# A change to a kernel

A Trainium2 kernel in Tile. Each change is traced through the code before it is run; then its result is given, and at the end why.

## The inputs

From the reference program:

~~~python
D_MODEL = 1024
BATCH = 1
SEQ = 2048
DEPTH = 1
HEAD_DIM = 64
NSA_HEADS = 8
NSA_KV_HEADS = 2
NSA_WIDTH = NSA_HEADS * HEAD_DIM
KV_WIDTH = NSA_KV_HEADS * HEAD_DIM
CONV_CH = D_MODEL - NSA_WIDTH
CMP_LEN = 32
CMP_STRIDE = 16
CMP_HIDDEN = 4 * HEAD_DIM
SLC_BLOCK = 64
SLC_TOPN = 8
WINDOW = 512
Q_BLOCK = 128
CONV_WIDTH = 31
FFN_HIDDEN = -(-8 * D_MODEL // (3 * 256)) * 256
ROPE_THETA = 10000.0
EPS = 1e-6
NEG = -1e30
FORCE = 1e6
IN_WIDTH = NSA_WIDTH + 6 * KV_WIDTH + 3 * NSA_HEADS + 2 * CONV_CH
kernel_name = "hymba_nsa_conformer_conv_hybrid"
_drawn_inputs = setup_inputs
def setup_inputs(seed: int = 0) -> dict:
    key = jax.random.key(seed)
    ks = jax.random.split(key, 24)
    f32 = jnp.float32
    L = DEPTH
    def nrm(k, shape, scale):
        return jax.random.normal(k, shape, f32) * scale
    def gain(k, n):
        return 1.0 + 0.02 * jax.random.normal(k, (L, n), f32)
    return {
        "x": jax.random.normal(ks[0], (BATCH, SEQ, D_MODEL), f32),
        "attn_norm_g": gain(ks[1], D_MODEL),
        "w_in": nrm(ks[2], (L, D_MODEL, IN_WIDTH), D_MODEL ** -0.5),
        "q_norm_g": gain(ks[3], HEAD_DIM),
        "k_norm_cmp_g": gain(ks[4], HEAD_DIM),
        "k_norm_slc_g": gain(ks[5], HEAD_DIM),
        "k_norm_win_g": gain(ks[6], HEAD_DIM),
        "cmp_pe_k": nrm(ks[7], (L, CMP_LEN, HEAD_DIM), 0.1),
        "cmp_w1_k": nrm(ks[8], (L, CMP_LEN * HEAD_DIM, CMP_HIDDEN), (CMP_LEN * HEAD_DIM) ** -0.5),
        "cmp_w2_k": nrm(ks[9], (L, CMP_HIDDEN, HEAD_DIM), CMP_HIDDEN ** -0.5),
        "cmp_pe_v": nrm(ks[10], (L, CMP_LEN, HEAD_DIM), 0.1),
        "cmp_w1_v": nrm(ks[11], (L, CMP_LEN * HEAD_DIM, CMP_HIDDEN), (CMP_LEN * HEAD_DIM) ** -0.5),
        "cmp_w2_v": nrm(ks[12], (L, CMP_HIDDEN, HEAD_DIM), CMP_HIDDEN ** -0.5),
        "conv_dw_w": nrm(ks[13], (L, CONV_WIDTH, 1, CONV_CH), CONV_WIDTH ** -0.5),
        "conv_dw_b": nrm(ks[14], (L, CONV_CH), 0.02),
        "conv_ln_g": gain(ks[15], CONV_CH),
        "conv_ln_b": nrm(ks[16], (L, CONV_CH), 0.02),
        "out_norm_nsa_g": gain(ks[17], NSA_WIDTH),
        "out_norm_conv_g": gain(ks[18], CONV_CH),
        "w_out": nrm(ks[19], (L, D_MODEL, D_MODEL), D_MODEL ** -0.5),
        "ffn_norm_g": gain(ks[20], D_MODEL),
        "w_gate_up": nrm(ks[21], (L, D_MODEL, 2 * FFN_HIDDEN), D_MODEL ** -0.5),
        "w_down": nrm(ks[22], (L, FFN_HIDDEN, D_MODEL), FFN_HIDDEN ** -0.5),
    }
def setup_inputs(seed=0):
    import zlib
    import numpy as np
    out = dict(_drawn_inputs(seed))
    spreads = {}
    factors = {'q_norm_g': 2.868,
     'k_norm_cmp_g': 3.542,
     'k_norm_slc_g': 8.0,
     'k_norm_win_g': 8.0,
     'conv_dw_b': 2.843,
     'conv_ln_g': 4.39,
     'conv_ln_b': 5.233,
     'out_norm_nsa_g': 5.599,
     'out_norm_conv_g': 5.543,
     'ffn_norm_g': 5.303}
    for name, (base, spread) in spreads.items():
        noise = np.random.default_rng([zlib.crc32(name.encode()), seed]).standard_normal(out[name].shape)
        drawn = base * np.exp(spread * noise) if base else spread * noise
        out[name] = __import__('jax').numpy.asarray(drawn.astype(out[name].dtype))
    for name, factor in factors.items():
        out[name] = (out[name] * factor).astype(out[name].dtype)
    return out
~~~

## The kernel

This version passes the check below. Parts that the changes do not touch are left out, as marked.

~~~python
import math
from contextlib import ExitStack
import concourse.bass as bass
import concourse.tile as tile
from concourse import mybir
from concourse.masks import make_identity
F32 = mybir.dt.float32
F32R = mybir.dt.float32r
F16 = mybir.dt.float16
BF16 = mybir.dt.bfloat16
AF = mybir.ActivationFunctionType
ALU = mybir.AluOpType
AX = mybir.AxisListType
PSUM = bass.MemoryType.PSUM
DRAM = bass.MemoryType.DRAM
D = 1024
T = 2048
KT = D // 128
NT = T // 128
HD = 64
# ... lines 21 to 23 left out
CW = 31
EPS = 1e-6
NEGM = -65504.0
BIGC = 16384.0
PSC = 64.0
VTOP = 512.0
KAUG = 100
RING = 8
HIP = 2000
RAWC = 1
TAILP = 200
# ... lines 35 to 46 stand in the diff
                if "A" in phases:
                    self.sa = pa1.enter_context(tc.tile_pool(name="sbA1", bufs=1, side="right"))
                    with ExitStack() as pa2:
                        tails = self.phase_A(pa2)
                pb = ctx.enter_context(ExitStack())
                if "B" in phases:
                    self.open_B(pb)
                with tc.high_priority(-TAILP):
                    for t in tails:
                        self.conv_tail(*t)
            with ExitStack() as pc:
# ... lines 58 to 61 left out
                elif "C" in phases:
                    with tc.tile_pool(name="psP", bufs=1, space=PSUM) as pp:
                        self.xp = (pp, "x", 2)
                        for b in range(NT):
                            for _ in self.project(b):
                                pass
            pb.close()
            if "C" in phases:
                with ExitStack() as pf:
                    self.ffn(pf)
            self.end()
    def end(self):
        pass
    def scratch(self):
# ... lines 76 to 82 stand in the diff
        nc.vector.tensor_copy(self.id16, self.id32)
        self.idm = c.tile([128, 128], F16, name="idm")
        nc.vector.tensor_scalar(self.idm, self.id32, BIGC, None, op0=ALU.mult)
        self.mhalf = c.tile([128, 32], F32, name="mhalf")
# ... lines 87 to 130 stand in the diff
        return bass.AP(tensor=ap.tensor, offset=ap.offset, ap=[[0, 128], [1, n]])
    def rsq(self, out, in_, mul, add):
        nc = self.nc
        nc.gpsimd.tensor_scalar(out, in_, mul, add, op0=ALU.mult, op1=ALU.add)
        n = out.shape[-1]
        nc.gpsimd.tensor_tensor(out, out, self.mhalf[:out.shape[0], :n], op=ALU.pow)
    def split_w(self, pool, src, nk, n, tag, bufs, gain=None, rbufs=2):
        nc = self.nc
        hi = pool.tile([128, nk, n], F32R, name=f"{tag}h", tag=f"{tag}h", bufs=bufs)
        lo = pool.tile([128, nk, n], F32R, name=f"{tag}l", tag=f"{tag}l", bufs=bufs)
        step = max(1, min(nk, 1120 // n))
        for k in range(0, nk, step):
            ks = slice(k, min(nk, k + step))
            m = ks.stop - k
            raw = pool.tile([128, step * n], F32, name="raw", tag="raw", bufs=rbufs)
            rv = raw[:, :m * n].rearrange("p (k c) -> p k c", c=n)
            for s, a, b in src:
                nc.sync.dma_start(rv[:, :, a:b], s[:, ks, :])
            if gain is None:
                nc.scalar.activation(hi[:, ks, :], rv, AF.Copy)
                nc.gpsimd.tensor_tensor(lo[:, ks, :], rv, hi[:, ks, :].bitcast(F32), op=ALU.subtract)
            else:
                nc.scalar.activation(hi[:, k, :], rv[:, 0, :], AF.Copy, scale=gain(k))
                nc.vector.scalar_tensor_tensor(lo[:, k, :], rv[:, 0, :], gain(k), hi[:, k, :].bitcast(F32),
                                               op0=ALU.mult, op1=ALU.subtract)
        return hi, lo
    def mm3(self, ps, ah, al, bh, bl, kts, first=True, last=True):
        nc = self.nc
        n = len(kts)
# ... lines 160 to 166 stand in the diff
        nc.sync.dma_start(x, src)
        sq = pool.tile([128, D], BF16, name="sq", tag="sq", bufs=1)
        ss = pool.tile([128, 1], F32, name="ss", tag="ss", bufs=4)
        nc.scalar.activation(sq, x, AF.Square, accum_out=ss)
        rs = pool.tile([128, 1], F32, name="rs", tag="rs", bufs=4)
# ... lines 172 to 180 stand in the diff
            g = self.vec[:, gcols[k]:gcols[k] + 1]
# ... lines 182 to 187 stand in the diff
        sa = self.sa
        ps = ctx.enter_context(tc.tile_pool(name="psA", bufs=1, space=PSUM))
# ... lines 190 to 250 stand in the diff
                        for par in range(2):
                            o = kct[par * 64:(par + 1) * 64, kv * 2 + g, :, q0:q0 + 32]
                            i_ = v[g * 64:(g + 1) * 64, par]
                            if par:
# ... lines 255 to 287 stand in the diff
        return pool.tile(shape, F32, name="x", tag=tag, bufs=bufs)
    def conv_tail(self, tt, parts, lng, lnb):
        nc, sb = self.nc, self.sa
        tp = self.xtile([128, 512])
        for j in range(4):
            nc.tensor.transpose(tp[:, j * 128:(j + 1) * 128], parts[j], self.id32)
        z = sb.tile([128, 512], F32, name="z", tag="z", bufs=2)
        nc.scalar.activation(z, tp, AF.Copy)
        st = sb.tile([128, 6], F32, name="st", tag="st", bufs=2)
        nc.vector.bn_stats(st, z)
        mv = sb.tile([128, 2], F32, name="mv", tag="mv", bufs=2)
        nc.vector.bn_aggr(mv, st)
        rs = sb.tile([128, 1], F32, name="rs1", tag="rs1", bufs=2)
        self.rsq(rs, mv[:, 1:2], 1.0, EPS)
        nc.vector.tensor_scalar(z, z, mv[:, 0:1], rs, op0=ALU.subtract, op1=ALU.mult)
        nc.vector.tensor_tensor(z, z, lng, op=ALU.mult)
        nc.vector.tensor_tensor(z, z, lnb, op=ALU.add)
        t = sb.tile([128, 512], F32, name="zt", tag="zt", bufs=1)
        nc.scalar.activation(t, z, AF.Tanh, scale=0.5)
        nc.vector.scalar_tensor_tensor(z, t, 1.0, z, op0=ALU.add, op1=ALU.mult)
        ss = sb.tile([128, 1], F32, name="ss1", tag="ss1", bufs=2)
        nc.scalar.activation(t, z, AF.Square, accum_out=ss)
# ... lines 310 to 338 stand in the diff
                         [xh[:, r].rearrange("p g n -> p (g n)") for r in range(NC)],
                         [xl[:, r].rearrange("p g n -> p (g n)") for r in range(NC)],
                         [(r, r) for r in range(NC)], first=q == 0, last=q == 16 // NC - 1)
        w2 = sb.tile([128, 2, HD], F32, name="cw2", tag="cw2", bufs=1)
# ... lines 343 to 353 stand in the diff
                nc.tensor.matmul(op[:, g, :], s2[hf][:, g * 128:(g + 1) * 128], w2[:, hf, :],
                                 start=(g == 0 and hf == 0), stop=(g == 1 and hf == 1), skip_group_check=True)
        y = sb.tile([128, 2, HD], F32, name="cy", tag="cy", bufs=1)
        nc.vector.tensor_scalar(y, op, 0.5, None, op0=ALU.mult)
        if kv == 0:
            cs = sb.tile([128, 2, HD], F32, name="ccs", tag="ccs", bufs=1)
            nc.sync.dma_start(cs, I["rope_cmp"])
            sq = sb.tile([128, 2, HD], F32, name="csq", tag="csq", bufs=1)
            nc.vector.tensor_tensor(sq, y, y, op=ALU.mult)
            ss = sb.tile([128, 2], F32, name="css", tag="css", bufs=1)
            nc.vector.tensor_reduce(ss, sq, axis=AX.X, op=ALU.add)
            self.rsq(ss, ss, 1.0 / HD, EPS)
            nc.vector.tensor_scalar(ss, ss, self.gsc[:, 3:4], None, op0=ALU.mult)
            nc.vector.tensor_tensor(y, y, ss[:, :, None].to_broadcast([128, 2, HD]), op=ALU.mult)
# ... lines 368 to 374 stand in the diff
                nc.vector.tensor_tensor(v[:, :, o], y[:, :, i_], cs[:, 1:2, o].to_broadcast([128, 2, 32]), op=ALU.mult)
            nc.vector.tensor_tensor(u, u, v, op=ALU.add)
            kn = sb.tile([128, 2, 2, HD], F16, name="ckn", tag="ckn", bufs=1)
            nc.vector.tensor_copy(kn, u[:, :, None, :].to_broadcast([128, 2, 2, HD]))
# ... lines 379 to 384 stand in the diff
                nc.tensor.transpose(tp[:, 1, g, :], kl[:, g].rearrange("p a d -> p (a d)"), self.id16)
            nc.vector.tensor_copy(self.kc1, tp[:, 0])
            nc.vector.tensor_copy(self.kc2, tp[:, 1])
        else:
            mx = sb.tile([128, 1], F32, name="cmx", tag="cmx", bufs=1)
            nc.vector.tensor_reduce(mx, y.rearrange("p g d -> p (g d)"), axis=AX.X, op=ALU.max,
                                    apply_absolute_value=True)
            sc = sb.tile([128, 1], F32, name="csc", tag="csc", bufs=1)
# ... lines 393 to 395 left out
            nc.vector.tensor_tensor(self.vc[:, :, 64:], y, self.vc[:, :, :64], op=ALU.subtract)
    def absscale(self, sc, inv, mx):
# ... lines 398 to 400 left out
        nc.vector.reciprocal(sc, inv)
    def open_B(self, ctx):
        nc, tc, I = self.nc, self.tc, self.I
        sb = self.sb = ctx.enter_context(tc.tile_pool(name="sbB", bufs=1, reuse_waits="tile"))
        self.ps = ctx.enter_context(tc.tile_pool(name="psB", bufs=1, space=PSUM, reuse_waits="tile"))
        self.xp = (self.ps, "x", 1)
        self.mk = sb.tile([128, 4 * 128 + 248], F16, name="mk")
        nc.sync.dma_start(self.mk, I["masks"])
        self.f12 = sb.tile([128, 12], F32, name="f12")
        for i, (a, b) in enumerate(((0, 8), (8, 10), (10, 12))):
            nc.vector.tensor_copy(self.f12[:, a:b], self.gsc[:, i:i + 1].to_broadcast([128, b - a]))
        mx = sb.tile([128, 2], F32, name="vmx")
        nc.vector.tensor_reduce(mx, self.vmax.rearrange("p t b -> p b t"), axis=AX.X, op=ALU.max)
# ... lines 414 to 418 left out
        nc.vector.tensor_scalar(self.nkc, self.kap[:, 2:3], -1.0, None, op0=ALU.mult)
        self.lns = sb.tile([128, 2], F32, name="lns")
        nc.vector.reciprocal(self.lns, self.kap[:, 0:2])
        nc.vector.tensor_scalar(self.lns, self.lns, math.log(PSC) / 16.0, None, op0=ALU.mult)
    def alloc_kv(self):
        nc, sb, I = self.nc, self.sb, self.I
        self.k1 = [sb.tile([128, 2, n * 128], F16, name=f"k1{i}") for i, n in enumerate((NT, RING))]
        self.k2 = [sb.tile([128, 2, n * 128], F16, name=f"k2{i}") for i, n in enumerate((NT, RING))]
        self.v = [sb.tile([128, n, 2, 130], F16, name=f"v{i}") for i, n in enumerate((NT, RING))]
        for b in range(2):
            for g in range(2):
                nc.sync.dma_start(self.k2[b][HD:KAUG, g, :], I["aug"][b][:, :self.k2[b].shape[2]])
# ... lines 431 to 433 left out
    def phase_B(self):
        self.r2 = {}
        sa = {i: self.prep0(i) for i in range(2)}
        st = {i: self.prep1(i, sa.pop(i)) for i in range(2)}
        sa[2] = self.prep0(2)
        self.prep2(0, st[0])
        for c in range(NT):
# ... lines 441 to 443 left out
            if c + 2 < NT:
                st[c + 2] = self.prep1(c + 2, sa.pop(c + 2))
            if c + 3 < NT:
                sa[c + 3] = self.prep0(c + 3)
            self.attend(c, st.pop(c), self.project(c - 1) if c and proj else None)
        if proj:
            for _ in self.project(NT - 1):
                pass
    def prep0(self, c):
        nc, sb, ps, I = self.nc, self.sb, self.ps, self.I
        t = lambda shape, dt, n, bufs=2: sb.tile(shape, dt, name=n, tag=n, bufs=bufs)
        cs = slice(c * 128, (c + 1) * 128)
        raw = t([128, 1048], F32, "raw", 1)
        nc.sync.dma_start(raw, self.qkv[c])
        rp = t([128, 2, HD], F32, "rp")
        nc.sync.dma_start(rp, I["rope_tok"][cs])
        r12 = raw[:, :768].rearrange("p (h d) -> p h d", d=HD)
        sq = t([128, 768], F32, "big", 2)
        nc.scalar.activation(sq, raw[:, :768], AF.Square)
        ss = t([128, 12], F32, "ss")
        nc.vector.tensor_reduce(ss, sq.rearrange("p (h d) -> p h d", d=HD), axis=AX.X, op=ALU.add)
# ... lines 465 to 468 left out
        nc.gpsimd.tensor_tensor(rg[:, :8], r12[:, :8], self.gq[:, 0:1, :].to_broadcast([128, 8, HD]), op=ALU.mult)
        nc.gpsimd.tensor_tensor(rg[:, 8:].rearrange("p (b g) d -> p b g d", b=2),
                                r12[:, 8:].rearrange("p (b g) d -> p b g d", b=2),
                                self.gq[:, 1:3, None, :].to_broadcast([128, 2, 2, HD]), op=ALU.mult)
        for a in range(2):
            o, i_ = slice(a * 32, a * 32 + 32), slice(32 - a * 32, 64 - a * 32)
            nc.vector.tensor_tensor(w[:, :, o], rg[:, :, i_], rp[:, 1:2, o].to_broadcast([128, 12, 32]), op=ALU.mult)
        nc.gpsimd.tensor_tensor(rg, rg, rp[:, 0:1, :].to_broadcast([128, 12, HD]), op=ALU.mult)
        eng = nc.gpsimd if c < EARLY else nc.vector
        eng.tensor_tensor(w, w, rg, op=ALU.add)
        eng.tensor_tensor(w, w, ss[:, :, None].to_broadcast([128, 12, HD]), op=ALU.mult)
        qn = t([128, 8, 2 * HD + 36], F16, "qn", 4)
        nc.scalar.activation(qn[:, :, HD:2 * HD], w[:, :8, :], AF.Copy)
        nc.vector.tensor_tensor(qn[:, :, :HD], w[:, :8, :], qn[:, :, HD:2 * HD], op=ALU.subtract)
        kn = t([128, 4, 2, HD], F16, "kn", 1)
        nc.scalar.activation(kn, w[:, 8:, None, :].to_broadcast([128, 4, 2, HD]), AF.Copy)
        kl = t([128, 4, HD], F16, "kl", 1)
        nc.vector.tensor_tensor(kl, w[:, 8:, :], kn[:, :, 0, :], op=ALU.subtract)
        pt = lambda dt, shape: ps.tile(shape, dt, name="pp", tag="pp", bufs=2)
# ... lines 488 to 491 left out
        nc.scalar.activation(r1, tq, AF.Copy)
        gw = t([128, 8, 3], F32, "gw", 4)
        nc.scalar.activation(gw, raw[:, 1024:1048].rearrange("p (h b) -> p h b", b=3), AF.Tanh, scale=0.5)
        nc.vector.tensor_scalar(gw, gw, 0.5, 0.5, op0=ALU.mult, op1=ALU.add)
# ... lines 496 to 502 left out
        for b in range(2):
            ks = slice(self.slot(b, c) * 128, (self.slot(b, c) + 1) * 128)
            nc.scalar.activation(self.k1[b][:, :, ks], tk[:, 2 * b:2 * b + 2, :], AF.Copy)
            nc.vector.tensor_copy(self.k2[b][:HD, :, ks], tk[:HD, 4 + 2 * b:6 + 2 * b, :])
        for b in range(2):
# ... lines 508 to 510 left out
            nc.scalar.activation(vh, vr, AF.Copy, scale=self.vsc[:, b:b + 1])
            nc.vector.scalar_tensor_tensor(vt[:, :, 65:129], vr, self.vsc[:, b:b + 1], vh,
                                           op0=ALU.mult, op1=ALU.subtract)
        return r1, qn, gw
    def prep1(self, c, st):
        nc, sb, ps, I = self.nc, self.sb, self.ps, self.I
        t = lambda shape, dt, n, bufs=2: sb.tile(shape, dt, name=n, tag=n, bufs=bufs)
        pt = lambda dt, shape: ps.tile(shape, dt, name="pp", tag="pp", bufs=2)
        cs = slice(c * 128, (c + 1) * 128)
# ... lines 520 to 524 left out
        for g in range(2):
# ... lines 526 to 533 left out
            gs = slice(g * 4, g * 4 + 4)
            nc.vector.tensor_reduce(mxc[:, gs], sc, axis=AX.X, op=ALU.max)
            nc.vector.tensor_scalar(mxc[:, gs], mxc[:, gs], -1048576.0, self.nkc, op0=ALU.max, op1=ALU.mult)
            for h in range(4):
                nc.scalar.activation(e[:, g * 4 + h, :], sc[:, h, :], AF.Exp, bias=mxc[:, g * 4 + h:g * 4 + h + 1],
                                     scale=self.kap[:, 2:3], accum_out=sm[:, g * 4 + h:g * 4 + h + 1])
        rc = t([128, 8], F32, "rc")
        nc.vector.tensor_scalar(rc, sm, 1e-30, None, op0=ALU.max)
        nc.vector.reciprocal(rc, rc)
        sel = None
        if c >= 4:
            ip = t([128, 2, 129], F32, "ip", 1)
            nc.vector.memset(ip[:, :, 0:1], 0.0)
            for g in range(2):
                nc.vector.tensor_scalar(ip[:, g, 1:], e[:, g * 4, :], rc[:, g * 4:g * 4 + 1], None, op0=ALU.mult)
                for h in range(g * 4 + 1, g * 4 + 4):
                    nc.vector.scalar_tensor_tensor(ip[:, g, 1:], e[:, h, :], rc[:, h:h + 1], ip[:, g, 1:],
                                                   op0=ALU.mult, op1=ALU.add)
            f = t([128, 32], F32, "force")
            nc.sync.dma_start(f, I["force"][cs])
# ... lines 554 to 557 left out
            nc.vector.tensor_reduce(s1, b4[:, :, :, 0:3], axis=AX.X, op=ALU.add)
            nc.vector.tensor_tensor(s2, bm, b4[:, :, :, 3], op=ALU.add)
            nc.vector.scalar_tensor_tensor(s1, s2, 0.5, s1, op0=ALU.mult, op1=ALU.add)
            nc.vector.tensor_tensor(s1, s1, f[:, None, :].to_broadcast([128, 2, 32]), op=ALU.add)
# ... lines 562 to 569 left out
        for g in range(2):
            tp = pt(F32, [128, 4, 128])
            for h in range(4):
                nc.tensor.transpose(tp[:, h, :], e[:, g * 4 + h, :], self.id32)
            ph = t([128, 4, 128], F16, "ph", 1)
            nc.scalar.activation(ph, tp, AF.Copy)
            pl = t([128, 4, 128], F16, "pl", 1)
            nc.vector.tensor_tensor(pl, tp, ph, op=ALU.subtract)
# ... lines 578 to 584 left out
            nc.scalar.activation(oc, uc[:, :, 0, :], AF.Copy)
            nc.vector.tensor_tensor(oc, oc, uc[:, :, 1, :], op=ALU.add)
            nc.vector.tensor_tensor(o[:, g * 4:g * 4 + 4, :], oc,
                                    rc[:, g * 4:g * 4 + 4, None].to_broadcast([128, 4, HD]), op=ALU.mult)
        if sel is None:
# ... lines 590 to 594 left out
    def prep2(self, c, st):
        nc, sb, ps = self.nc, self.sb, self.ps
        t = lambda shape, dt, n, bufs=2: sb.tile(shape, dt, name=n, tag=n, bufs=bufs)
        pt = lambda dt, shape: ps.tile(shape, dt, name="pp", tag="pp", bufs=2)
        r1, qn, sel, gw, o = st
        mm = t([128, 8, 2], F32, "mm")
        for br in range(2):
# ... lines 602 to 605 left out
            while ka <= c:
# ... lines 607 to 609 left out
                runs.append((ka, kb))
                ka = kb
            for ka, kb in runs:
                n = kb - ka
                s0 = self.slot(br, ka) * 128
# ... lines 615 to 617 left out
                for h0 in range(0, 8, per):
                    mp = pt(F32, [128, per, n * 128])
                    first = True
                    for kt, base in ((c, 0), (c - 4, 128)):
                        if ka <= kt < kb and (base == 0 or br == 1):
                            o_ = (kt - ka) * 128
                            nc.tensor.matmul(mp[:, :, o_:o_ + 128], self.idm,
                                             self.mk[:, None, base:base + 128].to_broadcast([128, per, 128]),
                                             start=first, stop=False, skip_group_check=True)
                            first = False
                    for hh in range(per):
                        h = h0 + hh
                        nc.tensor.matmul(mp[:, hh, :], r1[:, h, :], self.k1[br][:, h // 4, s0:s0 + n * 128],
                                         start=first, stop=True, skip_group_check=True)
                        first = False
                    nc.vector.tensor_reduce(bx[:, h0:h0 + per, 2 * (ka - k0):2 * (kb - k0)],
                                            mp.rearrange("p h (b x) -> p h b x", x=64), axis=AX.X, op=ALU.max)
# ... lines 635 to 642 left out
        for br, b0 in ((0, 128), (1, 162)):
# ... lines 644 to 651 left out
    def attend(self, c, st, fill):
        nc, sb, ps = self.nc, self.sb, self.ps
# ... lines 654 to 662 left out
        def score(job):
            n = len(job)
            s = ps.tile([128, 4, 2, 128], F32, name="s", tag="s", bufs=2)
            for i, (br, g, h0, kt, first, last) in enumerate(job):
                ks = slice(self.slot(br, kt) * 128, (self.slot(br, kt) + 1) * 128)
# ... lines 668 to 720 left out
        of = o.rearrange("p h d -> p (h d)")
        z = t([128, 512], BF16, "zo", 1)
        ss = t([128, 1], F32, "sso")
        nc.scalar.activation(z, of, AF.Square, accum_out=ss)
        self.rsq(ss, ss, 1.0 / 512, EPS)
        nc.scalar.activation(of, of, AF.Copy, scale=ss)
        nc.sync.dma_start(self.mixa[c], of)
    def open_project(self, ctx):
        tc, I = self.tc, self.I
        sb = self.sc = ctx.enter_context(tc.tile_pool(name="sbC", bufs=1, side="right", reuse_waits="tile"))
        wo = I["w_out"].rearrange("o (k p) c -> p (o k) c", p=128)
        g0 = self.col["out_norm_nsa_g"]
        with tc.high_priority(-WOP):
            self.wo = self.split_w(sb, [(wo, 0, D)], KT, D, "wo", 1, lambda k: self.vec[:, g0 + k:g0 + k + 1], RAWC)
    def project(self, tt):
        nc, I, sb = self.nc, self.I, self.sc
        x = I["x"].rearrange("b (n p) d -> (b n) p d", p=128)
        m = sb.tile([128, D], F32, name="raw", tag="raw", bufs=RAWC)
        nc.sync.dma_start(m[:, :512], self.mixa[tt])
        nc.sync.dma_start(m[:, 512:D], self.mixc[tt])
        th = sb.tile([128, KT, 128], F32R, name="mth", tag="mth", bufs=1)
        tl = sb.tile([128, KT, 128], F32R, name="mtl", tag="mtl", bufs=1)
        for k0 in range(0, KT, 4):
            tp = self.xtile([128, 4, 128])
# ... lines 745 to 750 left out
        wh, wl = self.wo
# ... lines 752 to 766 left out
    def ffn(self, ctx):
        nc, tc, I = self.nc, self.tc, self.I
        sb = ctx.enter_context(tc.tile_pool(name="sbF", bufs=1, reuse_waits="tile"))
        ps = ctx.enter_context(tc.tile_pool(name="psF", bufs=1, space=PSUM, reuse_waits="tile"))
# ... lines 771 to 773 left out
        gcols = [self.col["ffn_norm_g"] + k for k in range(KT)]
        kk = [(k, k) for k in range(KT)]
# ... lines 776 to 778 left out
        for b in range(2):
            first = gate_w(0)
            xh, xl = [], []
            for h in range(2):
                xs = [self.load_norm(sb, self.hd[b * 8 + h * 4 + i], "fx", 4) for i in range(4)]
                th = sb.tile([128, KT, 512], F32R, name="fth", tag="fth", bufs=2)
                tl = sb.tile([128, KT, 512], F32R, name="ftl", tag="ftl", bufs=2)
# ... lines 786 to 793 left out
            def up(j):
                ah = sb.tile([128, 1024], F32R, name="ah", tag="ah", bufs=3)
                al = sb.tile([128, 1024], F32R, name="al", tag="al", bufs=3)
# ... lines 797 to 893 left out
~~~

## The check

Each version is built for the chip and then run in the instruction-level simulator with its race detector on. The run must end, and the outputs must be finite and agree with the reference within bounds. A version can fail by a data race, a semaphore race, a deadlock, NaN or inf, wrong values, a read of memory that it has not written, or a refusal by the build. The simulator fills memory that was never written with NaN and refuses most reads of bytes that still belong to an earlier tile. Tile gives a tile its slot at its first write; tiles of one tag take their slots in the order in which the code first writes them, while other ready work may be reordered; a deadlock over slots is found when the kernel is built. The race detector takes semaphore waits and drains, with what follows from them, as order. Queue order serves between TensorE's matmuls and transposes, except in the row-tile case below; on another engine it does not order a compute instruction's write after an earlier compute instruction's read, whatever the distance. It also counts as data races, when nothing orders them, two engines on one PSUM bank and 32-partition quadrant, reads included; two matmuls from different row tiles of one tiling mode into one bank and quadrant; and two Pool instructions in which different Q7 cores both read or both write the same 16 partitions, the cores being counted from each operand's start partition. A wait on an engine's compute instruction covers its earlier compute instructions. Most reads of SBUF or PSUM bytes last written under another tensor's name are refused, padding included.

## Change 1, to the kernel above

~~~diff
--- before.py
+++ after.py
@@ -35,12 +35,16 @@
 WOP = 800
 EARLY = 2
 LOWP = 3000
+PACE = 3600
+KCP = 1
+PTAPS = ((0, 0, 0, 0), (0, 0, 0, 0))
 class Body:
     def __init__(self, tc, I, out, phases="ABC"):
         self.tc, self.nc, self.I, self.out = tc, tc.nc, I, out
         with ExitStack() as ctx:
             self.c = ctx.enter_context(tc.tile_pool(name="const", bufs=1))
             self.dr = ctx.enter_context(tc.tile_pool(name="dram", bufs=1, space=DRAM))
+            self.taps, self.credit = [], 0
             self.consts()
             tails = []
             with ExitStack() as pa1:
@@ -76,7 +80,7 @@
         for name, w in (("qkv", 1048), ("mixa", 512), ("mixc", 512), ("hd", D)):
             setattr(self, name, [self.dr.tile([128, w], F32, name=f"{name}{i}") for i in range(NT)])
     def consts(self):
-        nc, c, I = self.nc, self.c, self.I
+        nc, c = self.nc, self.c
         self.id32 = c.tile([128, 128], F32, name="id32")
         make_identity(nc, self.id32)
         self.id16 = c.tile([128, 128], F16, name="id16")
@@ -87,44 +91,46 @@
         nc.vector.memset(self.mhalf, -0.5)
         self.vec = c.tile([128, 64], F32, name="vec")
         self.wdw = c.tile([128, CW, 4], F32, name="wdw")
-        with self.tc.tile_pool(name="ps0", bufs=1, space=PSUM) as ps, self.tc.tile_pool(name="sb0", bufs=1) as s0:
-            rows = s0.tile([64, 128], F32, name="rows")
-            at = 0
-            self.col = {}
-            for name, n in (("attn_norm_g", 8), ("ffn_norm_g", 8), ("out_norm_nsa_g", 4),
-                            ("out_norm_conv_g", 4), ("conv_dw_b", 4)):
-                nc.sync.dma_start(rows[at:at + n, :], I[name].rearrange("o (r p) -> (o r) p", p=128))
-                self.col[name] = at
-                at += n
-            for name in ("cmp_pe_k", "cmp_pe_v"):
-                nc.sync.dma_start(rows[at:at + 16, :], I[name].rearrange("o (i l) d -> (o i) (l d)", l=2))
-                self.col[name] = at
-                at += 16
-            taps = s0.tile([CW * 4, 128], F32, name="taps")
-            nc.sync.dma_start(taps, I["conv_dw_w"].rearrange("o w i (j p) -> (o w i j) p", p=128))
-            p0 = ps.tile([128, 512], F32, name="p0")
-            nc.tensor.transpose(p0[:, :at], rows[:at, :], self.id32[:at, :at])
-            nc.tensor.transpose(p0[:, 128:128 + CW * 4], taps, self.id32[:CW * 4, :CW * 4])
-            nc.vector.tensor_copy(self.vec[:, :at], p0[:, :at])
-            nc.vector.tensor_scalar(self.wdw.rearrange("p w j -> p (w j)"), p0[:, 128:128 + CW * 4],
-                                    0.5, None, op0=ALU.mult)
         self.vmax = c.tile([128, NT, 2], F32, name="vmax")
         self.kc1 = c.tile([128, 2, 128], F16, name="kc1")
         self.kc2 = c.tile([128, 2, 128], F16, name="kc2")
         self.vc = c.tile([128, 2, 128], F16, name="vc")
         self.vcs = c.tile([128, 1], F32, name="vcs")
+        self.gq = c.tile([128, 4, HD], F32, name="gq")
+        self.gmx = c.tile([128, 4], F32, name="gmx")
+        self.kap = c.tile([128, 3], F32, name="kap")
+        self.gsc = c.tile([128, 4], F32, name="gsc")
         self.scratch()
-        self.gq = c.tile([128, 4, HD], F32, name="gq")
+    def load_consts(self, s0, ps):
+        nc, I = self.nc, self.I
+        rows = s0.tile([64, 128], F32, name="rows", tag="cy")
+        at = 0
+        self.col = {}
+        for name, n in (("attn_norm_g", 8), ("ffn_norm_g", 8), ("out_norm_nsa_g", 4),
+                        ("out_norm_conv_g", 4), ("conv_dw_b", 4)):
+            nc.sync.dma_start(rows[at:at + n, :], I[name].rearrange("o (r p) -> (o r) p", p=128))
+            self.col[name] = at
+            at += n
+        for name in ("cmp_pe_k", "cmp_pe_v"):
+            nc.sync.dma_start(rows[at:at + 16, :], I[name].rearrange("o (i l) d -> (o i) (l d)", l=2))
+            self.col[name] = at
+            at += 16
+        taps = s0.tile([CW * 4, 128], F32, name="taps", tag="cu")
+        nc.sync.dma_start(taps, I["conv_dw_w"].rearrange("o w i (j p) -> (o w i j) p", p=128))
+        p0 = ps.tile([128, 512], F32, name="p0", tag="tp", bufs=2)
+        nc.tensor.transpose(p0[:, :at], rows[:at, :], self.id32[:at, :at])
+        nc.tensor.transpose(p0[:, 128:128 + CW * 4], taps, self.id32[:CW * 4, :CW * 4])
+        nc.vector.tensor_copy(self.vec[:, :at], p0[:, :at])
+        nc.vector.tensor_scalar(self.wdw.rearrange("p w j -> p (w j)"), p0[:, 128:128 + CW * 4],
+                                0.5, None, op0=ALU.mult)
+    def qk_scales(self):
+        nc, I = self.nc, self.I
         for i, name in enumerate(("q_norm_g", "k_norm_slc_g", "k_norm_win_g", "k_norm_cmp_g")):
             nc.sync.dma_start(self.gq[:, i, :], self.bcast(I[name], HD))
-        self.gmx = c.tile([128, 4], F32, name="gmx")
         nc.vector.tensor_reduce(self.gmx, self.gq, axis=AX.X, op=ALU.max, apply_absolute_value=True)
         nc.vector.tensor_scalar(self.gmx, self.gmx, 1.0, None, op0=ALU.max)
-        self.kap = c.tile([128, 3], F32, name="kap")
         nc.vector.tensor_scalar(self.kap, self.gmx[:, 1:4], self.gmx[:, 0:1], 2.0 ** -15,
                                 op0=ALU.mult, op1=ALU.mult)
-        self.gsc = c.tile([128, 4], F32, name="gsc")
-        nc.vector.reciprocal(self.gsc, self.gmx)
         nc.vector.tensor_scalar(self.gmx, self.gmx, 1.0 / 64.0, None, op0=ALU.mult)
         nc.vector.reciprocal(self.gsc, self.gmx)
     def bcast(self, ap, n):
@@ -160,7 +166,14 @@
         for i, (ia, ib) in enumerate(kts):
             nc.tensor.matmul(ps, ah[ia], bh[ib], start=first and i == 0, stop=False)
             nc.tensor.matmul(ps, ah[ia], bl[ib], start=False, stop=False)
-            nc.tensor.matmul(ps, al[ia], bh[ib], start=False, stop=last and i == n - 1)
+            m = nc.tensor.matmul(ps, al[ia], bh[ib], start=False, stop=last and i == n - 1)
+            if self.taps:
+                self.credit += 3 * bh[ib].shape[-1]
+                if self.credit >= PACE:
+                    self.credit -= PACE
+                    self.tap(m)
+            else:
+                self.credit = 0
     def load_norm(self, pool, src, tag, bufs):
         nc = self.nc
         x = pool.tile([128, D], F32, name=tag, tag=tag, bufs=bufs)
@@ -172,9 +185,9 @@
         self.rsq(rs, ss, 1.0 / D, EPS)
         nc.vector.tensor_scalar(x, x, rs, None, op0=ALU.mult)
         return x
-    def transpose_split(self, ps, th, tl, srcs, gcols):
+    def transpose_split(self, ps, th, tl, srcs, gcols, ks=range(KT)):
         nc = self.nc
-        for k in range(KT):
+        for k in ks:
             tp = ps.tile([128, 512], F32, name="tp", tag="tp", bufs=2)
             for i in range(4):
                 nc.tensor.transpose(tp[:, i * 128:(i + 1) * 128], srcs(i, k), self.id32)
@@ -182,6 +195,21 @@
             nc.scalar.activation(th[:, k, :], tp, AF.Copy, scale=g)
             nc.vector.scalar_tensor_tensor(tl[:, k, :], tp, g, th[:, k, :].bitcast(F32),
                                            op0=ALU.mult, op1=ALU.subtract)
+    def tap(self, after=None):
+        nc = self.nc
+        w, acc, hc, j = self.taps.pop(0)
+        with self.tc.high_priority(-LOWP):
+            if w == 0:
+                b0 = self.col["conv_dw_b"] + j
+                i = nc.vector.tensor_scalar(acc, hc[:, 0:1024], self.wdw[:, 0, j:j + 1], self.vec[:, b0:b0 + 1],
+                                            op0=ALU.mult, op1=ALU.add)
+            else:
+                i = nc.vector.scalar_tensor_tensor(acc, hc[:, w:w + 1024], self.wdw[:, w, j:j + 1], acc,
+                                                   op0=ALU.mult, op1=ALU.add)
+        if after is not None:
+            self.tc.add_manual_dep(i.ins, after.ins.name,
+                                   mybir.DependencyInfo(mybir.DependencyClass.Sync, mybir.DependencyReason.DATA),
+                                   reason="taps keep pace with the matrix products")
     def phase_A(self, ctx):
         nc, tc, I = self.nc, self.tc, self.I
         sb = ctx.enter_context(tc.tile_pool(name="sbA", bufs=1))
@@ -190,61 +218,56 @@
         self.xp = (ps, "mm", 6)
         x = I["x"].rearrange("b (n p) d -> (b n) p d", p=128)
         w_in = I["w_in"].rearrange("o (k p) c -> p (o k) c", p=128)
+        kk = [(k, k) for k in range(KT)]
+        load = lambda s, h: [self.load_norm(sb, x[s * 8 + h * 4 + i], "x", 4) for i in range(4)]
+        xs = load(0, 0)
+        self.load_consts(sb, ps)
+        gcols = [self.col["attn_norm_g"] + k for k in range(KT)]
         halo = sa.tile([128, 4, CW - 1], F32, name="halo")
         nc.vector.memset(halo, 0.0)
-        lng = sa.tile([128, 512], F32, name="lng")
-        nc.sync.dma_start(lng, self.bcast(I["conv_ln_g"], 512))
-        lnb = sa.tile([128, 512], F32, name="lnb")
-        nc.sync.dma_start(lnb, self.bcast(I["conv_ln_b"], 512))
         kct = sb.tile([128, 4, 8, 129], F32, name="kct")
         nc.vector.memset(kct[:, :, :, 128:129], 0.0)
-        gcols = [self.col["attn_norm_g"] + k for k in range(KT)]
-        kk = [(k, k) for k in range(KT)]
-        for s in range(2):
-            xh, xl = [], []
+        def turn(xs):
+            th = sb.tile([128, KT, 512], F32R, name="xth", tag="xth", bufs=2)
+            tl = sb.tile([128, KT, 512], F32R, name="xtl", tag="xtl", bufs=2)
+            steps = [lambda k=k: self.transpose_split(ps, th, tl, lambda i, k: xs[i][:, k * 128:(k + 1) * 128],
+                                                      gcols, [k]) for k in range(KT)]
+            return (th, tl), steps
+        def step(steps, n=1):
+            for _ in range(min(n, len(steps))):
+                steps.pop(0)()
+        def colmm(c0, x2, w2):
+            p = ps.tile([128, 512], F32, name="mm", tag="mm", bufs=6)
+            self.mm3(p, [w2[0][:, k, c0:c0 + 128] for k in range(KT)], [w2[1][:, k, c0:c0 + 128] for k in range(KT)],
+                     [x2[0][:, k, :] for k in range(KT)], [x2[1][:, k, :] for k in range(KT)], kk)
+            return p
+        def conv_w(j):
+            g0, a0 = 1816 + j * 128, 1304 + j * 128
+            return self.split_w(sb, [(w_in[:, :, g0:g0 + 128], 0, 128), (w_in[:, :, a0:a0 + 128], 128, 256)],
+                                KT, 256, "w", 2)
+        def conv(j, x2, w2, between):
+            hc = sa.tile([128, 1024 + CW - 1], F32, name="hc", tag="hc", bufs=2)
+            nc.vector.tensor_copy(hc[:, :CW - 1], halo[:, j, :])
             for h in range(2):
-                xs = [self.load_norm(sb, x[s * 8 + h * 4 + i], "x", 4) for i in range(4)]
-                th = sb.tile([128, KT, 512], F32R, name="xth", tag="xth", bufs=2)
-                tl = sb.tile([128, KT, 512], F32R, name="xtl", tag="xtl", bufs=2)
-                self.transpose_split(ps, th, tl, lambda i, k: xs[i][:, k * 128:(k + 1) * 128], gcols)
-                xh.append(th)
-                xl.append(tl)
-            def colmm(c0, h, wh, wl):
-                p = ps.tile([128, 512], F32, name="mm", tag="mm", bufs=6)
-                self.mm3(p, [wh[:, k, c0:c0 + 128] for k in range(KT)],
-                         [wl[:, k, c0:c0 + 128] for k in range(KT)], [xh[h][:, k, :] for k in range(KT)], [xl[h][:, k, :] for k in range(KT)], kk)
-                return p
-            accs = []
-            for j in range(4):
-                g0, a0 = 1816 + j * 128, 1304 + j * 128
-                wh, wl = self.split_w(sb, [(w_in[:, :, g0:g0 + 128], 0, 128), (w_in[:, :, a0:a0 + 128], 128, 256)],
-                                      KT, 256, "w", 2)
-                hc = sa.tile([128, 1024 + CW - 1], F32, name="hc", tag="hc", bufs=2)
-                nc.vector.tensor_copy(hc[:, :CW - 1], halo[:, j, :])
-                sg = []
-                for h in range(2):
-                    p = colmm(0, h, wh, wl)
-                    t = sb.tile([128, 512], F32, name="sg", tag="sg", bufs=2)
-                    nc.scalar.activation(t, p, AF.Tanh, scale=0.5)
-                    sg.append(t)
-                for h in range(2):
-                    p = colmm(128, h, wh, wl)
-                    nc.vector.scalar_tensor_tensor(hc[:, CW - 1 + h * 512:CW - 1 + (h + 1) * 512], sg[h], 1.0, p,
-                                                   op0=ALU.add, op1=ALU.mult)
-                nc.vector.tensor_copy(halo[:, j, :], hc[:, 1024:1024 + CW - 1])
-                with tc.high_priority(-LOWP):
-                    acc = sa.tile([128, 1024], F32, name="acc", tag="acc", bufs=4)
-                    b0 = self.col["conv_dw_b"] + j
-                    nc.vector.tensor_scalar(acc, hc[:, 0:1024], self.wdw[:, 0, j:j + 1], self.vec[:, b0:b0 + 1],
-                                            op0=ALU.mult, op1=ALU.add)
-                    for w in range(1, CW):
-                        nc.vector.scalar_tensor_tensor(acc, hc[:, w:w + 1024], self.wdw[:, w, j:j + 1], acc,
-                                                       op0=ALU.mult, op1=ALU.add)
-                accs.append(acc)
-            wh, wl = self.split_w(sb, [(w_in[:, :, 512:768], 0, 256)], KT, 256, "w", 2)
+                p = colmm(0, x2[h], w2)
+                between(2 * h)
+                t = sb.tile([128, 512], F32, name="sg", tag="sg", bufs=1)
+                nc.scalar.activation(t, p, AF.Tanh, scale=0.5)
+                p = colmm(128, x2[h], w2)
+                between(2 * h + 1)
+                nc.vector.scalar_tensor_tensor(hc[:, CW - 1 + h * 512:CW - 1 + (h + 1) * 512], t, 1.0, p,
+                                               op0=ALU.add, op1=ALU.mult)
+            nc.vector.tensor_copy(halo[:, j, :], hc[:, 1024:])
+            acc = sa.tile([128, 1024], F32, name="acc", tag="acc", bufs=4)
+            for w in range(CW):
+                self.taps.append((w, acc, hc, j))
+            return acc
+        def kcvc_w():
+            return self.split_w(sb, [(w_in[:, :, 512:768], 0, 256)], KT, 256, "w", 2)
+        def kcvc(s, x2, w2):
             for kv in range(2):
                 for h in range(2):
-                    p = colmm(kv * 128, h, wh, wl)
+                    p = colmm(kv * 128, x2[h], w2)
                     q0 = s * 64 + h * 32
                     v = p.rearrange("p (q r two) -> p two r q", two=2, r=8)
                     for g in range(2):
@@ -255,33 +278,79 @@
                                 nc.vector.tensor_copy(o, i_)
                             else:
                                 nc.scalar.activation(o, i_, AF.Copy)
-            groups = [([(0, 256)], 0), ([(256, 512)], 256), ([(768, 896), (1024, 1152)], 512),
-                      ([(896, 1024), (1152, 1304)], 768)]
-            for gi, (segs, d0) in enumerate(groups):
-                src, at = [], 0
-                for a, b in segs:
-                    src.append((w_in[:, :, a:b], at, at + b - a))
-                    at += b - a
-                wh, wl = self.split_w(sb, src, KT, at, "w", 2)
-                if s == 1 and gi < 2:
-                    self.compress(sb, ps, kct, gi)
-                for i in range(8):
-                    tt = s * 8 + i
-                    h, o = divmod(i, 4)
-                    p = ps.tile([128, 512], F32, name="mm", tag="mm", bufs=6)
-                    xsl = slice(o * 128, (o + 1) * 128)
-                    self.mm3(p[:, :at], [xh[h][:, k, xsl] for k in range(KT)], [xl[h][:, k, xsl] for k in range(KT)],
-                             [wh[:, k, :] for k in range(KT)], [wl[:, k, :] for k in range(KT)], kk)
-                    e = sb.tile([128, 280], F32, name="ev", tag="ev", bufs=2)
-                    nc.scalar.activation(e[:, :at], p[:, :at], AF.Copy)
-                    if d0 == 768:
-                        nc.vector.tensor_reduce(self.vmax[:, tt, :], e[:, :256].rearrange("p (a b) -> p a b", a=2),
-                                                axis=AX.X, op=ALU.max, apply_absolute_value=True)
-                    nc.sync.dma_start(self.qkv[tt][:, d0:d0 + at], e[:, :at])
-            tails = [(s * 8 + i, [a[:, i * 128:(i + 1) * 128] for a in accs], lng, lnb) for i in range(8)]
-            if s == 0:
-                for t in tails:
-                    self.conv_tail(*t)
+        groups = [([(0, 256)], 0), ([(256, 512)], 256), ([(768, 896), (1024, 1152)], 512),
+                  ([(896, 1024), (1152, 1304)], 768)]
+        def rows_w(gi):
+            src, at = [], 0
+            for a, b in groups[gi][0]:
+                src.append((w_in[:, :, a:b], at, at + b - a))
+                at += b - a
+            return self.split_w(sb, src, KT, at, "w", 2), at, groups[gi][1]
+        def rows(s, h, x2, wg, between):
+            (wh, wl), at, d0 = wg
+            for i in range(4):
+                between()
+                tt = s * 8 + h * 4 + i
+                p = ps.tile([128, 512], F32, name="mm", tag="mm", bufs=6)
+                xsl = slice(i * 128, (i + 1) * 128)
+                self.mm3(p[:, :at], [x2[h][0][:, k, xsl] for k in range(KT)], [x2[h][1][:, k, xsl] for k in range(KT)],
+                         [wh[:, k, :] for k in range(KT)], [wl[:, k, :] for k in range(KT)], kk)
+                e = sb.tile([128, 280], F32, name="ev", tag="ev", bufs=2)
+                nc.scalar.activation(e[:, :at], p[:, :at], AF.Copy)
+                if d0 == 768:
+                    nc.vector.tensor_reduce(self.vmax[:, tt, :], e[:, :256].rearrange("p (a b) -> p a b", a=2),
+                                            axis=AX.X, op=ALU.max, apply_absolute_value=True)
+                nc.sync.dma_start(self.qkv[tt][:, d0:d0 + at], e[:, :at])
+        nothing = lambda *a: None
+        with tc.manual_schedule(engines={mybir.EngineType.PE}):
+            first, st0 = turn(xs)
+            step(st0, KT)
+            second, st1 = turn(load(0, 1))
+            tails = []
+            for s in range(2):
+                x2 = [first, second]
+                if s == 0:
+                    self.qk_scales()
+                    lng = sa.tile([128, 512], F32, name="lng")
+                    nc.sync.dma_start(lng, self.bcast(I["conv_ln_g"], 512))
+                    lnb = sa.tile([128, 512], F32, name="lnb")
+                    nc.sync.dma_start(lnb, self.bcast(I["conv_ln_b"], 512))
+                accs = []
+                for j in range(4):
+                    w2 = conv_w(j)
+                    def between(i):
+                        if j == 0 and i < 2:
+                            step(st1, 4)
+                        elif tails and i % 2:
+                            self.conv_tail(*tails.pop(0))
+                    accs.append(conv(j, x2, w2, between))
+                    if j == 1:
+                        kcvc(s, x2, kcvc_w())
+                while tails:
+                    self.conv_tail(*tails.pop(0))
+                comp = self.compress(sb, ps, kct) if s else None
+                pump = (lambda: next(comp, None)) if s else nothing
+                for gi in range(2):
+                    wg = rows_w(gi)
+                    for h in range(2):
+                        rows(s, h, x2, wg, pump)
+                wg = [rows_w(gi) for gi in (2, 3)]
+                for g in wg:
+                    rows(s, 0, x2, g, pump)
+                if s == 0:
+                    first, st0 = turn(load(1, 0))
+                    rows(s, 1, x2, wg[0], lambda: step(st0, 2))
+                    xs = load(1, 1)
+                    rows(s, 1, x2, wg[1], nothing)
+                    second, st1 = turn(xs)
+                else:
+                    for g in wg:
+                        rows(s, 1, x2, g, pump)
+                    for _ in comp:
+                        pass
+                while self.taps:
+                    self.tap()
+                tails = [(s * 8 + i, [a[:, i * 128:(i + 1) * 128] for a in accs], lng, lnb) for i in range(8)]
         return tails
     def xtile(self, shape):
         pool, tag, bufs = self.xp
@@ -310,29 +379,29 @@
         self.rsq(ss, ss, 1.0 / 512, 4.0 * EPS)
         nc.scalar.activation(z, z, AF.Copy, scale=ss)
         nc.sync.dma_start(self.mixc[tt], z)
-    def compress(self, sb, ps, kct, kv):
+    def compress(self, sb, ps, kct):
+        for kv in range(2):
+            yield from self.compress_one(sb, ps, kct, kv)
+    def compress_one(self, sb, ps, kct, kv):
         nc, I = self.nc, self.I
         nm = "kv"[kv]
         w1 = I[f"cmp_w1_{nm}"].rearrange("o (i p) c -> p (o i) c", p=128)
         pe0 = self.col[f"cmp_pe_{nm}"]
         hp = [ps.tile([128, 256], F32, name="mm", tag="mm", bufs=6) for _ in range(2)]
         NC = 2
-        zz = sb.tile([128, 2 * NC], F32, name="zz", tag="zz", bufs=1)
-        nc.vector.memset(zz, 0.0)
-        zv = zz.rearrange("p (a b c) -> p a b c", a=NC, b=2)
         for q in range(16 // NC):
             wh, wl = self.split_w(sb, [(w1[:, q * NC:(q + 1) * NC, :], 0, 256)], NC, 256, "wc", 2)
+            xf = sb.tile([128, NC, 2, 128], F32, name="cxf", tag="cxf", bufs=1)
             xh = sb.tile([128, NC, 2, 128], F32R, name="cxh", tag="cxh", bufs=1)
             xl = sb.tile([128, NC, 2, 128], F32R, name="cxl", tag="cxl", bufs=1)
-            nc.vector.tensor_copy(xh[:, :, :, 127:128], zv)
-            nc.vector.tensor_copy(xl[:, :, :, 127:128], zv)
             for r in range(NC):
                 i = q * NC + r
-                src = kct[:, kv * 2:kv * 2 + 2, i % 8, i // 8:i // 8 + 127]
+                src = kct[:, kv * 2:kv * 2 + 2, i % 8, i // 8:i // 8 + 128]
                 pe = self.vec[:, pe0 + i:pe0 + i + 1]
-                nc.scalar.activation(xh[:, r, :, :127], src, AF.Identity, bias=pe)
-                nc.vector.scalar_tensor_tensor(xl[:, r, :, :127], src, pe, xh[:, r, :, :127].bitcast(F32),
-                                               op0=ALU.add, op1=ALU.subtract)
+                nc.scalar.activation(xf[:, r], src, AF.Identity, bias=pe)
+            nc.scalar.activation(xh, xf, AF.Copy)
+            nc.gpsimd.tensor_tensor(xl, xf, xh.bitcast(F32), op=ALU.subtract)
+            yield
             for hf in range(2):
                 sl = slice(hf * 128, (hf + 1) * 128)
                 self.mm3(hp[hf], [wh[:, r, sl] for r in range(NC)], [wl[:, r, sl] for r in range(NC)],
@@ -343,11 +412,12 @@
         nc.sync.dma_start(w2, I[f"cmp_w2_{nm}"].rearrange("o (h p) d -> p (o h) d", p=128))
         s2 = []
         for hf in range(2):
-            t = sb.tile([128, 256], F32, name="cth", tag="cth", bufs=1)
+            t = sb.tile([128, 256], F32, name="cth", tag="sq", bufs=1)
             nc.scalar.activation(t, hp[hf], AF.Tanh, scale=0.5)
             s_ = sb.tile([128, 256], F32, name=f"cs{hf}", tag=f"cs{hf}", bufs=1)
             nc.vector.scalar_tensor_tensor(s_, t, 1.0, hp[hf], op0=ALU.add, op1=ALU.mult)
             s2.append(s_)
+        yield
         op = ps.tile([128, 2, HD], F32, name="mm", tag="mm", bufs=6)
         for g in range(2):
             for hf in range(2):
@@ -368,7 +438,7 @@
             nc.vector.tensor_tensor(y, y, self.gq[:, 3:4, :].to_broadcast([128, 2, HD]), op=ALU.mult)
             u = sb.tile([128, 2, HD], F32, name="cu", tag="cu", bufs=1)
             nc.vector.tensor_tensor(u, y, cs[:, 0:1, :].to_broadcast([128, 2, HD]), op=ALU.mult)
-            v = sb.tile([128, 2, HD], F32, name="cv", tag="cv", bufs=1)
+            v = sb.tile([128, 2, HD], F32, name="cv", tag="csq", bufs=1)
             for a in range(2):
                 o = slice(a * 32, a * 32 + 32)
                 i_ = slice(32 - a * 32, 64 - a * 32)
@@ -379,6 +449,7 @@
             kl = sb.tile([128, 2, 2, HD], F16, name="ckl", tag="ckl", bufs=1)
             nc.vector.memset(kl[:, :, 0, :], 0.0)
             nc.vector.tensor_tensor(kl[:, :, 1, :], u, kn[:, :, 0, :], op=ALU.subtract)
+            yield
             tp = ps.tile([128, 2, 2, 128], F16, name="tpc", tag="tp", bufs=2)
             for g in range(2):
                 nc.tensor.transpose(tp[:, 0, g, :], kn[:, g].rearrange("p a d -> p (a d)"), self.id16)
~~~

### Trace

1. Hunks in order.
 - Constants PACE, KCP, PTAPS, and `self.taps, self.credit`.
 - `consts` loses its pools "ps0" and "sb0". `load_consts` takes rows (tag "cy"), taps (tag "cu") and p0 (tag "tp") from the phase A pools. `qk_scales` fills gq, gmx, kap and gsc.
 - `mm3` keeps its last matmul and may call `tap`.
 - `transpose_split` gains `ks`.
 - `tap` pops one convolution tap and adds a dependency on a matmul.
 - `phase_A` is rewritten: PE under `manual_schedule`, "sg" bufs 2 to 1, "acc" bufs 4, "hc" bufs 2, "mm" bufs 6, tails of s=0 delayed into s=1.
 - `compress` becomes a generator, with a new "cxf", `src` 128 wide instead of 127, "cth" moved to tag "sq" and "cv" to "csq".

2. Constants. Are `vec`, `wdw` and `col` written before use? `self.load_consts(sb, ps)` precedes `gcols`, and the transposes come after it. The row count is 8+8+4+4+4 = 28, plus 32 = 60, so `rows[:60]` is fully written and fits 64 partitions. Taps has 31*4 = 124 partitions. p0 columns 0..59 and 128..251 are the only ones read, and both are written by transposes. PE writes PSUM and DVE reads it, which is legal. Closed by `rows[:at, :]`.

3. `qk_scales` runs at s=0. `compress` reads gq and gsc at s=1, and `open_B` reads gsc later. The removed first `reciprocal(self.gsc, self.gmx)` was overwritten by the second one, so no value is lost.

4. Shared tags. `rows` in "cy" is read only by a transpose, long before y is written. `csq` is last read by `tensor_reduce(ss, sq...)`, and `cv` is first written after that. `cth` takes 1024 bytes in "sq", whose tile takes 2048 bytes. By the time `compress` runs there are no more `load_norm` calls in phase A. These uses do not overlap in a circular way.

5. `src` at i=15 reads columns 1..128, and kct has 129. Column 128 comes from `memset(kct[:, :, :, 128:129], 0.0)`, and columns 0..127 come from `kcvc` for s=0 (0..63) and s=1 (64..127). At i=0 it reads 0..127. Row 127 of the compressed output was built from zeros and is now finite data. Does anything see it? Block 127 would end at token 127*16+31 = 2063, beyond 2047, so a causal mask hides it. The mask lines are left out. It may also enter the absolute maximum for the scale, but as a finite number. No NaN follows here.

6. The new Pool operation `nc.gpsimd.tensor_tensor(xl, xf, xh.bitcast(F32), ...)` has three SBUF operands on 128 partitions, which is legal. The scalar Copy from xf to xh reads what both `activation(xf[:, r], ...)` calls wrote (r = 0 and 1).

7. Taps at s=0. Each conv appends 31 taps with its acc. A full `colmm` adds 8*3*512 = 12288 credit, roughly 3.4 taps at PACE 3600. A tap depends on an earlier matmul. `while self.taps: self.tap()` empties the list at the end of s=0. The four acc tiles of s=0 fill the four "acc" slots, and the hc tiles are free again. Do s=0 convs stall? hc of j=2 needs the j=0 taps. Those need only free acc slots and past matmuls, or later pops whose matmuls must be reachable.

8. Are the j=0 taps all popped before hc of j=2 is needed? At s=0 the matmuls of conv 1 add 4*12288 and kcvc adds 4*12288, in all 98304, or 27 taps. The other 4 come in the first two products of conv 2. The wait on the value side can be met there, since the taps depend on matmuls that themselves get PSUM slots. That is tight but open.

9. Now s=1. The tails list holds 8 entries, and each one reads `[a[:, i * 128:(i + 1) * 128] for a in accs]`, that is, all four s=0 acc tiles. No s=0 acc is released until the transposes of tail 7 are done. When is tail 7 emitted? For j=0, `between(0)` and `between(1)` go to `step(st1, 4)`, so only `between(3)` pops a tail: tail 0. j=1 pops tails 1 and 2, j=2 pops 3 and 4, j=3 pops 5 and 6. Tail 7 comes from `while tails:` after conv 3.

10. The first tap of s=1 (w=0 on the new acc 0) is popped during conv 1. It is the first write of a fifth tile of "acc" with bufs=4. It must therefore wait for tail 7. All 31 taps of j=0 read hc of j=0, so that hc is held as well.

11. Does anything on the way to tail 7 need that hc? "hc" has bufs=2: j=0 and j=1 hold both slots. Conv 2 writes its hc by `tensor_copy(hc[:, :CW - 1], halo[:, j, :])` and by the `scalar_tensor_tensor` into columns 30 onward. Whichever write is first needs the slot of hc 0, which waits for taps 0..30 of j=0, and so for tail 7. Neither write can run.

12. How far can PE get? Conv 2, h=0: the gate product is drained by Tanh into the single "sg" slot, but the value product stays in its bank because its reader cannot run: 1 bank held. h=1: the Tanh needs "sg", which is still unread, so the gate bank is held (2) and the value bank too (3). Tails 3 and 4 pass through, since z and zt do not depend on hc. Conv 3: gate h=0 is held (4) and value h=0 is held (5). Tail 5 uses the sixth bank and frees it. Gate h=1 takes it (6). Value h=1 asks for a seventh "mm" slot with bufs=6. Nothing can free one.

13. Could tail 7 overtake? PE stands under `manual_schedule`. Apart from that, `xtile` gives tail 7 an "mm" tile, since `self.xp = (ps, "mm", 6)`, and tiles of one tag are first written in code order. Its transposes come behind the blocked value product of conv 3. The cycle is complete: value product of conv 3, "mm" slot, reader in conv 2, hc slot, taps of j=0, acc slot, tail 7, value product of conv 3. Priority `-LOWP` on the taps changes nothing, because the missing thing is a slot.

14. Was this avoided before? There, `if s == 0` ran all 8 conv tails before any s=1 conv was written, so the acc release lay ahead of the need.

15. The compressor's interleaving, briefly: hp holds two "mm" banks across yields and leaves four for the row products. Slots come from a free pool, so that alone does not close a cycle. The groups lie in separate banks, so their start flags do not disturb each other.

16. Weighing: the slot cycle of steps 9 to 13 holds on every schedule and is met while the kernel is built, before any value can be compared. The changed row 127 is a far smaller doubt and would appear later. The forecast is a deadlock over slots of "acc", "hc" and "mm" in the second half of phase A.

Verdict before the run: it deadlocks (chance of passing: 6 in 100).

### Result

The version deadlocked.

~~~text
DeadlockException: Deadlock detected!
Tile cw2_4169 (needed by I-4170, InstDMACopy from kernel.py::412) is waiting for a slot of tag 'cw2' (without tag= or offset=, a tile's tag is its name) of pool 'sbA' (bufs=1); all of that tag's slots are held by cw2_3594.
Tile hc_2738 (needed by I-2739, InstTensorCopy from kernel.py::250) is waiting for a slot of tag 'hc' (without tag= or offset=, a tile's tag is its name) of pool 'sbA1' (bufs=2); all of that tag's slots are held by hc_2207, hc_2411.
Tile acc_2398 (needed by I-2423, InstTensorScalarPtr from kernel.py::204) is waiting for a slot of tag 'acc' (without tag= or offset=, a tile's tag is its name) of pool 'sbA1' (bufs=4); all of that tag's slots are held by acc_1044, acc_498, acc_633, acc_908.
Tile cxf_3256 (needed by I-3259, InstActivation from kernel.py::401) is waiting for a slot of tag 'cxf' (without tag= or offset=, a tile's tag is its name) of pool 'sbA' (bufs=1); all of that tag's slots are held by cxf_3201.
Tile cxh_3202 (needed by I-3206, InstActivation from kernel.py::402) is waiting for a slot of tag 'cxh' (without tag= or offset=, a tile's tag is its name) of pool 'sbA' (bufs=1); all of that tag's slots are held by cxh_3146.
Tile sg_2854 (needed by I-2855, InstActivation from kernel.py::255) is waiting for a slot of tag 'sg' (without tag= or offset=, a tile's tag is its name) of pool 'sbA' (bufs=1); all of that tag's slots are held by sg_2768.
Tile raw_3363 (needed by I-3364, InstDMACopy from kernel.py::154) is waiting for a slot of tag 'raw' (without tag= or offset=, a tile's tag is its name) of pool 'sbA' (bufs=2); all of that tag's slots are held by raw_3252, raw_3308.
Tile wch_3250 (needed by I-3254, InstActivation from kernel.py::156) is waiting for a slot of tag 'wch' (without tag= or offset=, a tile's tag is its name) of pool 'sbA' (bufs=2); all of that tag's slots are held by wch_3139, wch_3195.
[cut]
~~~

## Trying a fix

Steps 9 to 13 found it: acc_2398 is the fifth "acc" tile, held off by four tiles that tail 7 still reads; hc_2738 is conv 2's, sg_2854 follows. Tail 7 must precede the unobtainable bank, so `between` has to pop tails sooner. The message is cut.

~~~diff
--- before.py
+++ after.py
@@ -322,5 +322,5 @@
                         if j == 0 and i < 2:
                             step(st1, 4)
-                        elif tails and i % 2:
+                        elif tails:
                             self.conv_tail(*tails.pop(0))
                     accs.append(conv(j, x2, w2, between))
~~~

Conv 0 now pops tails 0 and 1, conv 1 tails 2 to 5, conv 2 tails 6 and 7, the last while one value bank is held. Acc is then free, and the taps can free hc. Conv 3 still holds three banks until 62 taps are popped; with two compressor banks, one remains for the row products, which drain alone. That exact six is the main risk, beside hidden value faults. Chance of passing: 82 in 100.

The patched version passed the check.

The pass confirms that popping the tails sooner breaks the circle, and that the exact six banks of the forecast sufficed; nothing was run on a chip. The patch cures the fault for the check. It gives up the spacing of one tail for every two products in the s=1 convolutions and keeps the rest of the change. A third "hc" slot would by count leave tail 7 a bank too, but its 4224 bytes a partition do not fit in SBUF beside the pools as they stand.

## Why change 1 failed

The deciding rule comes from the stated check: a tile gets its slot at its first write, and tiles of one tag are first written in code order. A tail takes its tile from the "mm" tag, so it cannot overtake an earlier product that has no bank; PE under `manual_schedule` holds its transposes back as well. Before the change, the loop under `if s == 0` put every reader of the old accumulators ahead of the first convolution of s=1.

On a chip. The build stops while the instructions are being ordered, so no program exists and nothing reaches a chip.

The trace in hindsight. Steps 9 to 13 decided it. Recounted, 12288 credit per product, 27 taps from 98304, 31 reached in conv 2's second product, and banks 1 to 6 all hold. The printed entries confirm the acc and hc waits of steps 10 and 11 and the "sg" part of step 12; the "mm" waits of steps 12 and 13 are by count. Step 5 left row 127 to mask lines that are left out, and step 15 gave only a loose reason for the two `hp` banks. The patched version changes neither piece of code and passed, so neither is fatal under this check. The `cxf`, `cxh`, `wch`, `raw` and `cw2` waits fit a stalled PE downstream of the circle.

To carry over. When a change delays the readers of a fully used tag into the next pass, find the last reader in code order. Then count, tag by tag, whether that reader can be reached before the new pass runs out of slots, given the dependencies and what else must come in code order, such as the first writes of one tag and all work on a manually ordered engine.
